# A change to a kernel

A Trainium2 kernel in raw Bass. Each change is traced through the code before it is run; then its result is given, and at the end why.

## The inputs

From the reference program:

~~~python
D_MODEL = 1024
BATCH = 1
SEQ = 512
DEPTH = 1
D_POOL = D_MODEL // 2
POOL_WINDOWS = (2, 4, 8, 16)
N_POOL_GROUPS = len(POOL_WINDOWS)
POOL_GROUP_DIM = D_POOL // N_POOL_GROUPS
V_HEAD_DIM = 64
N_HEADS = (D_MODEL // 2) // V_HEAD_DIM
D_ATTN = N_HEADS * V_HEAD_DIM
D_MIX = D_POOL + D_ATTN
QK_NOPE_DIM = 64
QK_ROPE_DIM = 32
QK_DIM = QK_NOPE_DIM + QK_ROPE_DIM
Q_LORA_RANK = D_MODEL // 4
KV_LORA_RANK = D_MODEL // 8
ROPE_THETA = 10000.0
Q_BLOCK = 128
D_IN_PROJ = D_POOL + Q_LORA_RANK + KV_LORA_RANK + QK_ROPE_DIM
N_EXPERTS = 32
TOP_K = 4
D_EXPERT = D_MODEL
SWIGLU_ALPHA = 1.702
SWIGLU_LIMIT = 7.0
MOE_BLOCK = 128
RMS_EPS = 1e-6
H_A = 4
DK_A = 128
DV_A = 128
W_A = H_A * DV_A
CONV_W = 4
CHUNK = 64
H_B = 4
R_KV = 128
DV_B = 128
W_B = H_B * DV_B
H_IDX = 8
D_IDX = 64
TOPK_MAX = 256
N_BUCKETS = 32
MAX_EXACT = 16
MAX_DIST = 128
EPS = 1e-6
SPLITS = (3 * W_A, W_A, H_A, H_A, H_B * R_KV, R_KV, W_B, H_IDX * D_IDX, D_IDX, H_IDX)
D_IN = 3792
def setup_inputs(seed=0):
    out = dict(first_inputs(seed))
    for name, value in second_inputs(seed + 1).items():
        if name != "x":
            out[name + "_2"] = value
    return out
def setup_inputs(seed=0):
    import zlib
    import numpy as np
    out = dict(_drawn_inputs(seed))
    spreads = {}
    factors = {'b_gate_up': 8.0,
     'b_down': 8.0,
     'b_ada_2': 4.433,
     'g_gdn_2': 14.35,
     'g_kv_2': 8.0,
     'rel_bias_2': 2.917,
     'g_post_2': 3.882}
    for name, (base, spread) in spreads.items():
        noise = np.random.default_rng([zlib.crc32(name.encode()), seed]).standard_normal(out[name].shape)
        drawn = base * np.exp(spread * noise) if base else spread * noise
        out[name] = __import__('jax').numpy.asarray(drawn.astype(out[name].dtype))
    for name, factor in factors.items():
        out[name] = (out[name] * factor).astype(out[name].dtype)
    return out
~~~

## The kernel

This version passes the check below. Parts that the changes do not touch are left out, as marked.

~~~python
import math
from contextlib import ExitStack
import numpy as np
import concourse.bass as bass
from concourse import mybir
P = 128
F32, BF16, F16 = mybir.dt.float32, mybir.dt.bfloat16, mybir.dt.float16
F32R = mybir.dt.float32r
I32, U32 = mybir.dt.int32, mybir.dt.uint32
ALU = mybir.AluOpType
ACT = mybir.ActivationFunctionType
AX = mybir.AxisListType.X
S, D = 512, 1024
T, KT = S // P, D // P
# ... lines 15 to 32 left out
HA, HB, HI, DI = 4, 4, 8, 64
# ... lines 34 to 54 left out
def constants():
# ... lines 56 to 75 left out
    levels = np.zeros((P, 9 * P), np.float32)
    levels[:, 7 * P:8 * P] = part + free == P - 1
    levels[:, 8 * P:] = np.where(part <= free, 0.0, NEG)
    for n in range(7):
# ... lines 80 to 82 left out
        levels[:, n * P:(n + 1) * P] = put_at
# ... lines 84 to 89 left out
    return c, levels, onehot
class Place:
    def __init__(self, base, at, end):
        self.base, self.at, self.end = base, at, end
# ... lines 94 to 114 left out
def build(nc, a, out):
    with ExitStack() as ctx:
        sems, stages = {}, []
        def sig(name):
            if name not in sems:
                sems[name] = nc.alloc_semaphore(f"{name}_{len(stages)}")
            return sems[name]
        def retire(kept=""):
            done = [n for n in sems if not (kept and n.startswith(kept))]
            nc.clear_and_free_semaphores([sems.pop(n) for n in done])
            nc.all_engine_barrier()
            stages.append(len(done))
        ring = ctx.enter_context(nc.sbuf_tensor("ring", [P, RING], F32))
        rest = ctx.enter_context(nc.sbuf_tensor("rest", [P, REST], F32))
        base = {"ring": nc.sbuf_base - 4 * (RING + REST), "rest": nc.sbuf_base - 4 * REST}
        def rounded(name, where, at, n):
            return nc.alloc_sbuf_tensor_at(name, [P, n], F32R, offset=base[where] + 4 * at)[:]
        assert RAW + 2 * EARLY == CHUNKS
        places = [("ring", at) for at in range(RAW * 2048, RING, 2048)]
        places += [("rest", at) for at in range(PARTS_AT, PARTS_END, 2048)]
        parts = [rounded(f"part{n}", where, at, 2048) for n, (where, at) in enumerate(places)]
        hi = parts[0:EARLY] + parts[2 * EARLY:EARLY + PARTS]
        lo = parts[EARLY:2 * EARLY] + parts[EARLY + PARTS:]
        bank = [ctx.enter_context(nc.psum_tensor(f"bank{n}", [P, 512], F32)) for n in range(8)]
        keep = Place(rest, 0, REST)
        m = {"hi": hi, "lo": lo, "ring": ring, "rest": rest, "rounded": rounded, "bank": bank, "sig": sig}
        m["results"] = [ring[:, at + n * D:at + (n + 1) * D] for at in (RAW * 2048, (RAW + EARLY) * 2048) for n in range(4)]
        m["hT"] = ring[:, 12288:16384].rearrange("p (k n) -> p k n", k=KT)
        m["xg"] = ring[:, 20480:24576].rearrange("p (t d) -> p t d", t=T)
        m["x"] = keep.take(T, D)
        m["con"] = keep.take(NCON)
        m["vecT"] = keep.take(P)
        m["mod_scale"] = keep.take(KT)
        m["mod_shift"] = keep.take(KT)
        m["gate_row"] = keep.take(D)
        m["ident_b"] = keep.take(P, dt=BF16)
        m["ones_b"] = keep.take(P, dt=BF16)
        m["strict_b"] = keep.take(P, dt=BF16)
        m["negmask_b"] = keep.take(P, dt=BF16)
        m["slot"] = keep.take(T, E + 2)
        m["gates"] = keep.take(T, TOPK)
        m["dest"] = keep.take(T, TOPK, dt=I32)
        m["extra"] = keep.take(4 * MAX_EXTRA)
        m["extra_i"] = keep.take(2 * MAX_EXTRA + 2, dt=I32)
        m["first_free"] = keep.at
        m["gateT"] = keep.take(T, P, parts=E)
        m["b_down"] = keep.take(D, parts=E)
        m["free"] = keep.at
        m["x_dram"] = nc.dram_tensor("x_rows", [S, D], F32, kind="Internal").ap()
        m["h2_dram"] = nc.dram_tensor("h2_rows", [S, D], F32, kind="Internal").ap()
        m["y_dram"] = nc.dram_tensor("expert_rows", [(E - 1) * P, D], F32, kind="Internal").ap()
        m["bias_dram"] = nc.dram_tensor("bias_by_distance", [HB, S + P], F32, kind="Internal").ap()
        m["late_end"] = m["first_free"] + 9 * D
        m["f"] = expert_places(m, Place(rest, m["free"], PARTS_AT))
        first_block(nc, a, m)
        retire(("chunk_loaded", "rows_loaded", "x_stored"))
        experts(nc, a, m)
        retire("slot_loaded")
        second_block(nc, a, m, out)
def con(m, name, n, parts=P):
    return m["con"][0:parts, CON[name]:CON[name] + n]
def col(m, name, n=0, parts=P):
    at = VEC[name] + n
    return m["vecT"][0:parts, at:at + 1]
class Chain:
    def __init__(self, eng, sem):
        self.eng, self.sem, self.n = eng, sem, 0
    def link(self, ins):
        self.n += 1
        ins.then_inc(self.sem, 1)
        self.eng.wait_ge(self.sem, self.n)
def newton(nc, chain, y, v, tmp):
    chain.link(nc.vector.scalar_tensor_tensor(out=tmp, in0=v, scalar=-0.5, in1=y, op0=ALU.mult, op1=ALU.mult))
    chain.link(nc.vector.tensor_tensor(tmp, tmp, y, ALU.mult))
    return nc.vector.scalar_tensor_tensor(out=y, in0=tmp, scalar=1.5, in1=y, op0=ALU.add, op1=ALU.mult)
def first_block(nc, a, m):
    sig, bank, ring, rest, x = m["sig"], m["bank"], m["ring"], m["rest"], m["x"]
    keep = Place(rest, m["first_free"], REST)
    ident, ones = con(m, "ident", P), con(m, "ones", P)
    ident_b, negmask_b, ones_b, strict_b = m["ident_b"], m["negmask_b"], m["ones_b"], m["strict_b"]
    link_v, link_a, link_p = sig("A_vector_own"), sig("A_scalar_own"), sig("A_pool_own")
    head = Place(ring, 0, 8 * 2048)
    xn = head.take(T, D)
    hT = head.take(KT, S)
    w_swap = head.take(2, 2 * P)
    w_q, w_qr = head.take(2, H1 * NOPE), head.take(2, H1 * ROPE)
    w_pool = head.take(GROUPS, P)
    qT = xn.rearrange("p a b -> p (a b)").rearrange("p (h s) -> p h s", h=H1)
    kT = hT
    tail = Place(ring, 8 * 2048, RING)
    w_in = tail.take(KT, D_IN1)
    w_out = ring[:, 8 * 2048:RING].rearrange("p (k n) -> p k n", k=KT)
    late = Place(rest, keep.at, REST)
    acc, w_ada = late.take(3 * D), late.take(2, 3 * D)
    probs, probsT = keep.take(2, S), keep.take(2, S)
    rope_c, rope_s = keep.take(S), keep.take(S)
# ... lines 211 to 264 left out
    count, one_e = (room.take(E) for _ in range(2))
    gsum, ginv = room.take(T), room.take(T)
    SCALE = QK ** -0.5
# ... lines 268 to 276 left out
    with nc.Block() as block:
        @block.sync
        def _(sp):
# ... lines 280 to 295 left out
            for name, src in rows:
                sp.dma_start(vec[VEC[name]:VEC[name] + src.shape[0], :], src).then_inc(sig("vec_loaded"), 16)
# ... lines 298 to 302 left out
            for k in range(2):
                src = a["w_q_b"][0, k * P:(k + 1) * P, :].rearrange("p (h c) -> p h c", h=H1)
                sp.dma_start(w_q[:, k, :].rearrange("p (h c) -> p h c", h=H1), src[:, :, 0:NOPE]).then_inc(sig("w_q_loaded"), 16)
                sp.dma_start(w_qr[:, k, :].rearrange("p (h c) -> p h c", h=H1), src[:, :, NOPE:QK]).then_inc(sig("w_q_loaded"), 16)
            src = a["w_kv_b"][0].rearrange("p (h c) -> p h c", h=H1)
            sp.dma_start(w_k.rearrange("p (h c) -> p h c", h=H1), src[:, :, 0:NOPE]).then_inc(sig("w_kv_loaded"), 16)
            sp.dma_start(w_v.rearrange("p (h c) -> p h c", h=H1), src[:, :, NOPE:P]).then_inc(sig("w_kv_loaded"), 16)
# ... lines 310 to 339 left out
        def _(pool):
# ... lines 341 to 346 left out
            for k in range(2):
                src = w_qr[:, k, :].rearrange("p (h c) -> p h c", h=H1)
                dst = w_swap[:, k, :].rearrange("p (h c) -> p h c", h=H1)
                nc.gpsimd.tensor_copy(dst[:, :, 0:16], src[:, :, 16:32])
                ins = nc.gpsimd.tensor_copy(dst[:, :, 16:32], src[:, :, 0:16])
# ... lines 352 to 387 left out
        def _(act):
# ... lines 389 to 458 left out
            for i in range(N_ATT):
# ... lines 460 to 462 left out
                nc.scalar.activation(probs[:, i % 2, 0:keys(i)], bank[i % 2][:, 0:keys(i)], ACT.Exp,
                                     bias=rowmax[:, i:i + 1], scale=SCALE,
# ... lines 465 to 975 left out
def load_chunk(sp, a, m, e, c, slot, name="chunk_loaded"):
    dst = raw_slot(m, slot)
    if c < 8:
        src = a["w_gate_up"][0, e].rearrange("(k p) n -> p k n", p=P)[:, c, :]
    else:
        src = a["w_down"][0, e].rearrange("(k p q) n -> p k (q n)", p=P, q=2)[:, c - 8, :]
    sp.dma_start(dst, src).then_inc(m["sig"](f"{name}{c}"), 16)
# ... lines 983 to 1040 left out
        at = keep.align(LINE, LINE // 2)
# ... lines 1042 to 1054 left out
    keep.at = m["late_end"]
# ... lines 1056 to 1073 left out
def experts(nc, a, m):
    sig, bank, ring = m["sig"], m["bank"], m["ring"]
# ... lines 1076 to 1095 left out
    with nc.Block() as block:
        @block.sync
        def _(sp):
# ... lines 1099 to 1103 left out
            def store_rows(e):
                sp.wait_ge(sig("y_ready"), e + 3)
                sp.dma_start(m["y_dram"][bass.ts(e, P), :], y).then_inc(sig("y_stored"), 16)
# ... lines 1107 to 1147 left out
        def _(pool):
# ... lines 1149 to 1166 left out
            for n in range(T * TOPK):
# ... lines 1168 to 1172 left out
                pool.indirect_dma_start(out=m["results"][n % 8], out_offset=None, in_=m["y_dram"],
                                        in_offset=bass.IndirectOffsetOnAxis(ap=m["dest"][:, n // TOPK, n % TOPK:n % TOPK + 1].bitcast(U32), axis=0)).then_inc(sig(f"result_loaded{n}"), 16)
# ... lines 1175 to 1279 left out
        def _(pe):
# ... lines 1281 to 1333 left out
            def biases(i):
                for g in range(4):
                    nc.tensor.matmul(bank[g][:], pick[0:96, bass.ds(i, 1)].broadcast_to([96, P]), b_gu[0:96, g * 512:(g + 1) * 512], start=False, stop=False, skip_group_check=True)
# ... lines 1337 to 1439 left out
        def _(dve):
# ... lines 1441 to 1448 left out
            def list_of(e):
                for t in range(T):
                    ins = V.tensor_scalar(hot[:, t, :], iota, m["slot"][:, t, bass.ds(e, 1)], None, ALU.is_equal)
# ... lines 1452 to 1575 left out
def gather_rows(pool, m, f):
    return pool.indirect_dma_start(out=f["xg"], out_offset=None, in_=m["h2_dram"],
                                   in_offset=bass.IndirectOffsetOnAxis(ap=f["index"].bitcast(U32), axis=0))
# ... lines 1579 to 1581 left out
    sig, A, xn, c = m["sig"], nc.scalar, m["f"]["xn"], slice(t, t + 1)
# ... lines 1583 to 1588 left out
    sig, V, c = m["sig"], nc.vector, slice(t, t + 1)
# ... lines 1590 to 1593 left out
    sig, c = m["sig"], slice(t, t + 1)
# ... lines 1595 to 1601 left out
    sig = m["sig"]
# ... lines 1603 to 1606 left out
    sig = m["sig"]
# ... lines 1608 to 1610 left out
    sig, xn = m["sig"], m["f"]["xn"]
# ... lines 1612 to 1617 left out
            ins = nc.tensor.transpose(m["bank"][SUM_BANKS[2 * t + h]][:, (k % 4) * P:(k % 4 + 1) * P], xn[t][:, k * P:(k + 1) * P], con(m, "ident", P))
        ins.then_inc(sig(pre + "hT_turned"), 1)
def act_turned(nc, act, m, pre, t):
    act.wait_ge(m["sig"](pre + "hT_turned"), 2 * t + 1)
    for k in range(4):
        ins = nc.scalar.activation(m["hT"][:, k, t * P:(t + 1) * P], m["bank"][SUM_BANKS[2 * t]][:, k * P:(k + 1) * P], ACT.Identity, bias=m["mod_shift"][:, k:k + 1], scale=m["mod_scale"][:, k:k + 1])
# ... lines 1624 to 1631 left out
    at = GROUPS2[n // 2] + 256 * (n % 2)
# ... lines 1633 to 1637 left out
def extra_expert(eng, m, j):
    return eng.value_load(m["extra_i"][0:1, bass.ds(j, 1)], min_val=0, max_val=E - 1)
def wait_all_else(eng, m):
    sig = m["sig"]
# ... lines 1642 to 1648 left out
    sig, f = m["sig"], m["f"]
# ... lines 1650 to 1663 left out
    sig, f = m["sig"], m["f"]
# ... lines 1665 to 1674 left out
    sig, bank, f = m["sig"], m["bank"], m["f"]
# ... lines 1676 to 1702 left out
def extra_pe(nc, pe, m, n):
    sig, bank, ring, f, ident = m["sig"], m["bank"], m["ring"], m["f"], con(m, "ident", P)
# ... lines 1705 to 1707 left out
    with pe.If(n > 0):
        wait_all_else(pe, m)
        with pe.Fori(0, n) as j:
# ... lines 1711 to 1724 left out
            for h in range(2):
                for g in range(2):
                    o = g * DE + h * 512
                    nc.tensor.matmul(bank[2 * h + g][:], m["pick"][0:96, bass.ds(e, 1)].broadcast_to([96, P]), m["b_gu"][0:96, o:o + 512], start=True, stop=False, skip_group_check=True)
# ... lines 1729 to 1762 left out
def extra_dve(nc, dve, m, n):
    sig, bank, f, iota, x = m["sig"], m["bank"], m["f"], con(m, "iota", P), m["x"]
# ... lines 1765 to 1767 left out
    with dve.If(n > 0):
        wait_all_else(dve, m)
        with dve.Fori(0, n) as j:
            e = extra_expert(dve, m, j)
            for t in range(T):
                ins = V.tensor_scalar(hot[:, t, :], iota, m["extra"][:, bass.ds(j, 1)], m["slot"][:, t, bass.ds(e, 1)], ALU.add, ALU.is_equal)
# ... lines 1774 to 1787 left out
            for t in range(T):
                ins = V.tensor_scalar(hot_gate[:, t, :], hot[:, t, :], f["total"][:, t, bass.ds(e, 1)], None, ALU.mult)
# ... lines 1790 to 1808 left out
def second_block(nc, a, m, out):
    sig, bank, ring, rest, x = m["sig"], m["bank"], m["ring"], m["rest"], m["x"]
# ... lines 1811 to 1837 left out
    levels, w_uv = tables.take(9, P), tables.take(HB, P)
    keep.align(LINE)
    z_a, at_z_b = keep.take(HA, S), keep.at
    z_b = keep.take(HB, S)
    iqT = z_b
    over_rows = Place(rest, m["first_free"], m["first_free"] + 4 * D + LINE)
    q_bT = over_rows.take(HB, S)
# ... lines 1845 to 1858 left out
    bias = keep.take(HB, S)
# ... lines 1860 to 1872 left out
    bucket_rows, rel_bias, bias_row = before_z[0:BUCKETS, 0:S + P], before_z[0:BUCKETS, S + P:S + P + HB], before_z[0:HB, D:D + S + P]
# ... lines 1874 to 1877 left out
    diff, decay_row = early[0] + [inverseT[:, 2], inverseT[:, 3]], early[1] + [inverse[:, 2], inverse[:, 3]]
    ob = [part.rearrange("p (h n) -> p h n", h=HB) for part in (var, inv)]
    o_square, o_var, o_scale = taps[:, :, 0:S], s1, s2
    SCALE_B = P ** -0.5
    N_B = T * HB
    def heads(b):
        return bank[b][:].rearrange("p (h n) -> p h n", h=HA)
    OUT_BANKS = (2, 3, 6, 7)
    INDEX_BANKS = (2, 3, 5, 0)
    def tiles_before(n):
        return 2 * n + 1 if n else 0
    mix_hi = m["rounded"]("mix_hi", "rest", at_bias, HB * S).rearrange("p (h n) -> p h n", h=HB)
    mix_lo = m["rounded"]("mix_lo", "rest", at_z_b, HB * S).rearrange("p (h n) -> p h n", h=HB)
    w_out_hi = m["rounded"]("w_out_hi", "rest", (m["first_free"] + LINE - 1) // LINE * LINE, 4 * D).rearrange("p (k n) -> p k n", k=4)
    w_out_lo = m["rounded"]("w_out_lo", "ring", 4 * 4096 + 2 * D, 4 * D).rearrange("p (k n) -> p k n", k=4)
    late_hi = m["rounded"]("late_hi", "rest", at_ik, 3 * D).rearrange("p (k n) -> p k n", k=3)
    first_hi = m["rounded"]("first_hi", "rest", at_tables, D)
    late_lo = m["rounded"]("late_lo", "ring", 4 * 4096, 2 * D).rearrange("p (k n) -> p k n", k=2)
    first_lo = m["rounded"]("first_lo", "ring", 4 * 4096 + 6 * D, 2 * D).rearrange("p (k n) -> p k n", k=2)
    DELTA_ROWS = (2, 3, 0, 1)
    delta_hi = {2: late_hi[:, 0, :], 3: late_hi[:, 1, :], 0: first_hi, 1: late_hi[:, 2, :]}
    delta_lo = {2: late_lo[:, 0, :], 3: late_lo[:, 1, :], 0: first_lo[:, 0, :], 1: first_lo[:, 1, :]}
    mixT_hi = [m["rounded"](f"mixT_hi{t}", "rest", at, HA * P).rearrange("p (h n) -> p h n", h=HA)
               for t, at in enumerate((at_probsT, at_probsT + S, at_ik + 3 * D, at_last))]
    mixT_lo = m["rounded"]("mixT_lo", "ring", 3 * 4096, HA * S).rearrange("p (h n) -> p h n", h=HA)
    def w_out_rows(k):
        return w_out[:, (k - 2) % KT, :]
    with nc.Block() as block:
        @block.sync
        def _(sp):
            sp.dma_start(w_small[:, :, 0:72], a["w_in_2"][0, :, 3720:3792].rearrange("(k p) n -> p k n", p=P)).then_inc(sig("w_small_loaded"), 16)
            sp.dma_start(w_small[:, :, 72:80], a["w_in_2"][0, :, 2048:2056].rearrange("(k p) n -> p k n", p=P)).then_inc(sig("w_small_loaded"), 16)
            sp.dma_start(w_small[:, :, 80:208], a["w_in_2"][0, :, 2568:2696].rearrange("(k p) n -> p k n", p=P)).then_inc(sig("w_small_loaded"), 16)
            sp.dma_start(g_kv, a["g_kv_2"].partition_broadcast(P)).then_inc(sig("g_kv_loaded"), 16)
            sp.dma_start(a_log, a["a_log_2"].partition_broadcast(P)).then_inc(sig("decay_loaded"), 16)
            sp.dma_start(dt_bias, a["dt_bias_2"].partition_broadcast(P)).then_inc(sig("decay_loaded"), 16)
            sp.dma_start(bucket_rows, a["buckets"]).then_inc(sig("buckets_loaded"), 16)
            sp.dma_start(rel_bias, a["rel_bias_2"]).then_inc(sig("buckets_loaded"), 16)
            def next_half(n):
                sp.wait_ge(sig("tile_done"), tiles_before(n - 2))
                load_columns(sp, a, m, n).then_inc(sig(f"slot_loaded{n % 3}"), 16)
            sp.wait_ge(sig("bias_row_ready"), 1)
# ... lines 1920 to 1926 stand in the diff
            sp.dma_start(levels, a["levels"].rearrange("p (n c) -> p n c", n=9)).then_inc(sig("levels_loaded"), 16)
            sp.dma_start(w_uv, a["w_uv_2"][0].rearrange("h r d -> r h d")).then_inc(sig("w_uv_loaded"), 16)
            for n in range(3, 2 * len(GROUPS2)):
                next_half(n)
            sp.wait_ge(sig("chunks_ready"), T)
            sp.wait_ge(sig("qg_ready"), T)
            sp.wait_ge(sig("kv_turned"), T)
            for k in (2, 3, 4, 5, 6, 7, 0, 1):
                if k == 0:
                    sp.wait_ge(sig("inverseT_last"), T)
                sp.dma_start(w_out_rows(k), a["w_out_2"][0, k * P:(k + 1) * P, :]).then_inc(sig("w_out_loaded"), 16)
            for t in range(T):
                sp.wait_ge(sig("x_out"), t + 1)
                sp.dma_start(out[0, t * P:(t + 1) * P, :], x[:, t, :]).then_inc(sig("out_stored"), 16)
            sp.wait_ge(sig("out_stored"), 16 * T)
        @block.gpsimd
        def _(pool):
            chain = Chain(pool, sig("D_pool_own"))
            pool.wait_ge(sig("half_ready"), 1)
            def root_of(v, y):
                return nc.gpsimd.tensor_tensor(y, v, half.broadcast_to([P, v.shape[1]]), ALU.pow)
            pool.wait_ge(sig("var_ready"), 1)
            root_of(ssv, ssi).then_inc(sig("ckv_root"), 1)
            nc.gpsimd.memset(qkvT[:, :, 0:3], 0.0)
            nc.gpsimd.memset(taps[:, 0, 0:3], 0.0)
            nc.gpsimd.memset(taps[:, 1, 0:3], 0.0).then_inc(sig("taps_zero"), 1)
            pool.wait_ge(sig("qk_var_ready"), 1)
            nc.gpsimd.tensor_tensor(k_scale, qk_var[:, :, 4:8], half.unsqueeze(2).broadcast_to([P, T, 4]), ALU.pow).then_inc(sig("qk_root"), 1)
            def step(i):
                n, t = i // T, i % T
                if n == 0:
                    pool.wait_ge(sig("LT_ready"), t + 1)
                if 2 <= i < T + 2:
                    pool.wait_ge(sig("joined"), i - 1)
                elif i >= 2:
                    pool.wait_ge(sig("cross_done"), i - 1 - T)
                nc.gpsimd.tensor_tensor(step_L[:, i % 2], LT[:, t], repeat(levels[:, n, :], HA), ALU.mult).then_inc(sig("step_ready"), 1)
            def sum_bias(j):
                t, h = j // HB, j % HB
                n = (t + 1) * P
# ... lines 1967 to 1973 stand in the diff
            pool.wait_ge(sig("levels_loaded"), 16)
            for i in range(T):
                step(i)
            sum_bias(0)
            sum_bias(1)
            step(T)
            step(T + 1)
            for i in range(T, 7 * T):
                if i + 2 < 7 * T:
                    step(i + 2)
                if i - T + 2 < N_B:
                    sum_bias(i - T + 2)
            for t in range(T):
                pool.wait_ge(sig("o_var_ready"), t + 1)
                nc.gpsimd.tensor_tensor(o_scale[:, t, :], o_var[:, t, :], half.broadcast_to([P, HA]), ALU.pow).then_inc(sig("o_root"), 1)
            for t in range(T):
                pool.wait_ge(sig("post_var"), t + 1)
                root_of(ssv[:, t:t + 1], ssi[:, t:t + 1]).then_inc(sig("post_root"), 1)
        @block.scalar
        def _(act):
            chain = Chain(act, sig("D_scalar_own"))
            A = nc.scalar
            for t in range(T):
                ins = A.activation(x[:, t, :], m["xg"][:, t, :], ACT.Copy, scale=m["scale_x"][:, t:t + 1])
            ins.then_inc(sig("x_normed"), 1)
            def make_hi(n):
                act.wait_ge(sig(f"slot_loaded{n % 3}"), 16 * (n // 3 + 1))
                if n >= 2:
                    act.wait_ge(sig("tile_done"), tiles_before(n - 1))
                A.activation(w_hi[n % 2], halves[n % 3], ACT.Copy).then_inc(sig("w_hi_ready"), 1)
            def copy_iq(n):
                i = n + 1 if n else 0
                act.wait_ge(sig("tile_done"), i + 1)
                A.activation(iqT[:, n, :], bank[i % 2][:], ACT.Copy).then_inc(sig("tile_read"), 1)
            act.wait_ge(sig("x_normed"), 1)
            for n in range(2):
                A.activation(hT_hi[n], hT[:, 4 * n:4 * n + 4, :], ACT.Copy).then_inc(sig("hT_hi_ready"), 1)
            copy_iq(0)
            make_hi(0)
            make_hi(1)
            act.wait_ge(sig("tile_done"), 2)
            A.activation(ikT[0:64, :], bank[1][0:64, :], ACT.Copy)
            A.activation(ikT[64:128, :], bank[1][0:64, :], ACT.Copy).then_inc(sig("tile_read"), 1)
            act.wait_ge(sig("bias_row_done"), 1)
            A.activation(bias_row[:, 0:S], bank[7][0:HB, :], ACT.Copy)
            A.activation(bias_row[:, S:S + P], bank[6][0:HB, 0:P], ACT.Copy).then_inc(sig("bias_row_ready"), 1)
# ... lines 2020 to 2023 left out
            for t in range(T):
                src = bank[6 + t // 3][:, (t % 3) * 144 + 16:(t % 3) * 144 + 144]
                ins = A.activation(square[:, 0, t * P:(t + 1) * P], src, ACT.Square, accum_out=ss[:, t:t + 1])
# ... lines 2027 to 2037 left out
            A.activation(ckvT, bank[4][:], ACT.Copy).then_inc(sig("ckvT_ready"), 1)
# ... lines 2039 to 2046 left out
                    act.wait_ge(sig("relu_read"), i - 1)
                A.activation(relu[:, i % 2, 0:n], bank[INDEX_BANKS[i % 4]][:, 0:n], ACT.Relu).then_inc(sig("relu_ready"), 1)
            act.wait_ge(sig("taps_zero"), 1)
            def tail_of(n):
                act.wait_ge(sig("conv_ready"), n + 1)
                act.wait_ge(sig("relu_read"), 3 * HI)
                A.activation(relu[:, n % 2, :], qkvT[:, n, :], ACT.Sigmoid).then_inc(sig("conv_sigm"), 1)
                if n < 8:
                    act.wait_ge(sig("silu_ready"), n + 1)
                    if n >= 2:
                        act.wait_ge(sig("qk_summed"), n - 1)
                    A.activation(square[:, n % 2, :], qkvT[:, n, :], ACT.Square).then_inc(sig("qk_squared"), 1)
            for n in range(12):
                act.wait_ge(sig("tile_done"), 6 + n)
                if n >= 2:
                    act.wait_ge(sig("conv_ready"), n - 1)
                A.activation(taps[:, n % 2, 3:S + 3], bank[(5 + n) % 2][:], ACT.Copy)
                A.activation(qkvT[:, n, 3:S], bank[(5 + n) % 2][:, 0:S - 3], ACT.Copy, scale=col(m, "conv", n)).then_inc(sig("tile_read"), 1)
                if n % 2:
                    make_hi(4 + n // 2)
                tail_of(n)
            def exp_diff(t):
                act.wait_ge(sig("diff_ready"), t + 1)
                chain.link(A.activation(diff[t], diff[t], ACT.Exp))
                act.wait_ge(sig("scales_ready"), 1)
                for h in range(HA):
                    ins = A.activation(diff[t][:, h, :], diff[t][:, h, :], ACT.Copy, scale=k_gain[:, t, h:h + 1])
                ins.then_inc(sig("decay_ready"), 1)
            def exp_rows(t):
                A.activation(decay_row[t], heads(2 + t), ACT.Exp).then_inc(sig("decay_row_ready"), 1)
            for n in range(12):
                i = 17 + n
                act.wait_ge(sig("tile_done"), i + 1)
                dst = (z_a, z_b, q_bT)[n // 4][:, n % 4, :]
                if n == 0:
                    act.wait_ge(sig("bias_stored"), 16)
                A.activation(dst, bank[i % 2][:], ACT.Copy).then_inc(sig("tile_read"), 1)
                if n % 2 and 10 + n // 2 < 2 * len(GROUPS2):
                    make_hi(10 + n // 2)
                if n < 8:
                    if n >= 2:
                        act.wait_ge(sig("z_ready"), n - 1)
# ... lines 2089 to 2098 stand in the diff
                    A.activation(gl, gl, ACT.Exp)
                    A.activation(egl, egl, ACT.Exp).then_inc(sig("eg_ready"), 1)
                if 5 <= n <= 8:
                    exp_diff(n - 5)
                    exp_rows(n - 5)
            def scale_k(t):
                act.wait_ge(sig("kv_turned"), t + 1)
                act.wait_ge(sig("kv_scales"), 1)
                for h in range(HA):
                    A.activation(wT[:, t, h, :], heads(6)[:, h, :], ACT.Copy, scale=eg[:, t, h:h + 1])
                    ins = A.activation(kg[:, t, h, :], heads(6)[:, h, :], ACT.Copy, scale=egl[:, t, h:h + 1])
                ins.then_inc(sig("kg_ready"), 1)
            for t in range(T - 1):
                scale_k(t)
            def copy_cross(i):
                act.wait_ge(sig("cross_done"), i + 1 - T)
                act.wait_ge(sig("joined"), i - 1)
                A.activation(cross[:, i % 2], bank[0][:].rearrange("p (h n) -> p h n", h=HA), ACT.Copy).then_inc(sig("cross_ready"), 1)
            def exp_probs(j):
                n = (j // HB + 1) * P
                act.wait_ge(sig("rowmax_ready"), j + 1)
                if j >= 2:
                    act.wait_ge(sig("probs_turned"), j - 1)
                A.activation(probs[:, j % 2, 0:n], logits[:, j % 2, 0:n], ACT.Exp, bias=rowmax[:, j:j + 1], accum_out=rowsum[:, j:j + 1]).then_inc(sig("probs_exp"), 1)
            def copy_probsT(j):
                n = (j // HB + 1) * P
                act.wait_ge(sig("probs_turned"), j + 1)
                if j >= 2:
                    act.wait_ge(sig("weighed"), j - 1)
                A.activation(probsT[:, j % 2, 0:n], bank[6][:, 0:n], ACT.Copy).then_inc(sig("probsT_ready"), 1)
            def copy_ob(t):
                act.wait_ge(sig("weighed"), HB * (t + 1))
                if t >= 2:
                    act.wait_ge(sig("uv_done"), t - 1)
                A.activation(ob[t % 2], heads(7), ACT.Copy).then_inc(sig("ob_ready"), 1)
            def split_out(n):
                act.wait_ge(sig("w_out_loaded"), 16 * 6)
                act.wait_ge(sig("b_logits_done"), N_B)
                A.activation(w_out_hi[:, 2 * n:2 * n + 2, :], w_out[:, 2 + 2 * n:4 + 2 * n, :], ACT.Copy).then_inc(sig("w_out_hi_ready"), 1)
            def split_mix():
                act.wait_ge(sig("b_gated"), T)
# ... lines 2140 to 2148 left out
            for i in range(T, 7 * T):
# ... lines 2150 to 2157 left out
                if 2 <= j < N_B + 2 and (j - 2) % HB == HB - 1:
                    copy_ob((j - 2) // HB)
# ... lines 2160 to 2201 left out
        def _(pe):
            M = nc.tensor
            def tile(i, w, c0, n):
                if i >= 2:
                    pe.wait_ge(sig("tile_read"), i - 1)
                for k in range(KT):
                    ins = M.matmul(bank[i % 2][0:n, :], w[:, k, c0:c0 + n], hT[:, k, :], start=(k == 0), stop=(k == KT - 1))
                ins.then_inc(sig("tile_done"), 1)
            def split_tile(n, c):
# ... lines 2211 to 2215 left out
                for k in range(KT):
                    for w, h in ((w_hi[n % 2], hT_hi), (w_lo[n % 3], hT_hi), (w_hi[n % 2], hT_lo)):
                        ins = M.matmul(bank[i % 2][:], w[:, k, o], h[k // 4][:, k % 4, :], start=(k == 0 and h is hT_hi and w is w_hi[n % 2]), stop=(k == KT - 1 and h is hT_lo))
# ... lines 2219 to 2222 left out
            tile(1, w_small, 0, DI)
            pe.wait_ge(sig("buckets_loaded"), 32)
            M.matmul(bank[7][0:HB, :], rel_bias, bucket_rows[:, 0:S], start=True, stop=True)
            M.matmul(bank[6][0:HB, 0:P], rel_bias, bucket_rows[:, S:S + P], start=True, stop=True).then_inc(sig("bias_row_done"), 1)
            pe.wait_ge(sig("bias_row_ready"), 1)
            for t in range(T):
                o = bank[6 + t // 3][:, (t % 3) * 144:(t % 3) * 144 + 144]
                for k in range(KT):
                    ins = M.matmul(o, hT[:, k, t * P:(t + 1) * P], w_small[:, k, DI:208], start=(k == 0), stop=(k == KT - 1), skip_group_check=True)
                if t >= 2:
                    ins.then_inc(sig("small_done"), 1)
            split_tile(0, 1)
            split_tile(1, 0)
            pe.wait_ge(sig("ckv_ready"), 1)
            for q in range(T):
                ins = M.transpose(bank[4][:, q * P:(q + 1) * P], ckv[:, q, :], ident)
            ins.then_inc(sig("ckv_turned"), 1)
            split_tile(1, 1)
            pe.wait_ge(sig("tile_read"), 5)
            for i in range(3 * HI):
                t, h = 1 + i // HI, i % HI
                r = slice(64 * (h % 2), 64 * (h % 2) + 64)
                if i >= 4:
                    pe.wait_ge(sig("relu_ready"), i - 3)
                M.matmul(bank[INDEX_BANKS[i % 4]][:, 0:(t + 1) * P], iqT[r, h // 2, t * P:(t + 1) * P], ikT[r, 0:(t + 1) * P], start=True, stop=True).then_inc(sig("index_done"), 1)
            pe.wait_ge(sig("small_ready"), 1)
            def qk_sum(n):
                pe.wait_ge(sig("qk_squared"), n + 1)
                for t in range(T):
                    at = 8 * t + n
                    ins = M.matmul(bank[7][:, at:at + 1], square[:, n % 2, t * P:(t + 1) * P], ones[:, 0:1], start=True, stop=True, skip_group_check=True)
                ins.then_inc(sig("qk_summed"), 1)
            for n in range(12):
                if n == 1:
                    pe.wait_ge(sig("relu_ready"), 3 * HI)
                split_tile(2 + n // 2, n % 2)
                if 2 <= n <= 9:
                    qk_sum(n - 2)
            def sum_g():
                pe.wait_ge(sig("g_ready"), 1)
                pe.wait_ge(sig("ckv_ready"), 1)
# ... lines 2264 to 2278 stand in the diff
                    ins = M.matmul(bank[2 + t][:, o], g[:, t, h:h + 1].broadcast_to([P, P]), upper, start=True, stop=True, skip_group_check=True)
                ins.then_inc(sig("rows_done"), 1)
            def chunk_scores(t):
                c = slice(t * P, (t + 1) * P)
                if t:
                    pe.wait_ge(sig("chunks_ready"), t)
                for h in range(HA):
                    o = slice(h * P, (h + 1) * P)
                    M.matmul(bank[0][:, o], qkvT[:, 4 + h, c], qkvT[:, 4 + h, c], start=True, stop=True, skip_group_check=True)
                    ins = M.matmul(bank[1][:, o], qkvT[:, 4 + h, c], qkvT[:, h, c], start=True, stop=True, skip_group_check=True)
                ins.then_inc(sig("kk_done"), 1)
            def turn_kv(t):
                c = slice(t * P, (t + 1) * P)
                if t:
                    pe.wait_ge(sig("kg_ready"), t)
                    pe.wait_ge(sig("v_scaled"), t)
                for h in range(HA):
                    o = slice(h * P, (h + 1) * P)
                    M.transpose(bank[6][:, o], qkvT[:, 4 + h, c], ident)
                    ins = M.transpose(bank[7][:, o], qkvT[:, 8 + h, c], ident)
                ins.then_inc(sig("kv_turned"), 1)
            for n in range(12):
                split_tile(8 + n // 2, n % 2)
                if n == 0:
# ... lines 2303 to 2310 stand in the diff
            def turn_step(t):
                pe.wait_ge(sig("step_ready"), t + 1)
                if t >= 2:
                    pe.wait_ge(sig("inverse_step"), t - 1)
                for h in range(HA):
                    ins = M.transpose(bank[2 + t % 2][:, h * P:(h + 1) * P], step_L[:, t % 2, h, :], ident)
                ins.then_inc(sig("joined"), 1)
            def turn_inverse(i):
                pe.wait_ge(sig("inverse_step"), i + 1)
                if i >= 2:
                    pe.wait_ge(sig("inverseT_step"), i - 1)
                for h in range(HA):
                    ins = M.transpose(bank[4 + i % 2][:, h * P:(h + 1) * P], inverse[:, i % T, h, :], ident)
                ins.then_inc(sig("inverse_turned"), 1)
            def cross_of(i):
                t = i % T
                if i > T:
                    pe.wait_ge(sig("cross_ready"), i - T)
                pe.wait_ge(sig("step_ready"), i + 1)
                pe.wait_ge(sig("inverse_step"), i - T + 1)
                for h in range(HA):
                    ins = M.matmul(bank[0][:, h * P:(h + 1) * P], step_L[:, i % 2, h, :], inverse[:, t, h, :], start=True, stop=True, skip_group_check=True)
                ins.then_inc(sig("cross_done"), 1)
            def b_logits(j):
                t, h = j // HB, j % HB
                if j:
                    pe.wait_ge(sig("logits_ready"), j)
                if j >= HB + 3:
                    pe.wait_ge(sig("b_gated"), (j - 3) // HB)
                M.matmul(bank[1][:, 0:(t + 1) * P], q_bT[:, h, t * P:(t + 1) * P], ckvT[:, 0:(t + 1) * P], start=True, stop=True).then_inc(sig("b_logits_done"), 1)
            def b_turn(j):
                pe.wait_ge(sig("probs_ready"), j + 1)
                if j:
                    pe.wait_ge(sig("probsT_ready"), j)
                for k in range(j // HB + 1):
                    ins = M.transpose(bank[6][:, k * P:(k + 1) * P], probs[:, j % 2, k * P:(k + 1) * P], ident)
                ins.then_inc(sig("probs_turned"), 1)
            def b_weigh(j):
                t, h = j // HB, j % HB
                pe.wait_ge(sig("probsT_ready"), j + 1)
                if h == 0 and t:
                    pe.wait_ge(sig("ob_ready"), t)
                for k in range(t + 1):
                    ins = M.matmul(bank[7][:, h * P:(h + 1) * P], ckv[:, k, :], probsT[:, j % 2, k * P:(k + 1) * P], start=(k == 0), stop=(k == t), skip_group_check=True)
                ins.then_inc(sig("weighed"), 1)
            def b_values(t, j):
                pe.wait_ge(sig("ob_ready"), t + 1)
                pe.wait_ge(sig("logits_ready"), min(j + 1, N_B))
# ... lines 2359 to 2365 stand in the diff
            turn_step(0)
            turn_kv(1)
            chunk_scores(2)
            turn_step(1)
            turn_inverse(0)
            turn_kv(2)
            chunk_scores(3)
            turn_step(2)
            turn_inverse(1)
            turn_kv(3)
            turn_step(3)
            pe.wait_ge(sig("chunks_ready"), T)
            pe.wait_ge(sig("ckvT_ready"), 1)
            pe.wait_ge(sig("w_uv_loaded"), 16)
            for i in range(T, 7 * T):
                j = i - T
                cross_of(i)
                if j < N_B:
                    b_logits(j)
                if i > T:
                    join(nc, pe, m, i - 1, cross, inverseT)
                if i - 2 < 6 * T:
                    turn_inverse(i - 2)
                if j == 1:
                    pe.wait_ge(sig("kg_ready"), T)
                if 1 <= j <= N_B:
                    b_turn(j - 1)
                if j == 2:
                    pe.wait_ge(sig("v_scaled"), T)
                if 2 <= j < N_B + 2:
                    b_weigh(j - 2)
                if 3 <= j < N_B + 3 and (j - 3) % HB == HB - 1:
                    b_values((j - 3) // HB, j)
            join(nc, pe, m, 7 * T - 1, cross, inverseT)
            def uw(t):
                pe.wait_ge(sig("inverseT_last"), t + 1)
                if t >= 2:
                    pe.wait_ge(sig("u_ready"), t - 1)
                    pe.wait_ge(sig("wT_ready"), t - 1)
                for h in range(HA):
                    o = slice(h * P, (h + 1) * P)
                    M.matmul(bank[2 + t % 2][:, o], inverseT[:, t, h, :], u_sb[:, t, h, :], start=True, stop=True, skip_group_check=True)
                    ins = M.matmul(bank[6 + t % 2][:, o], wT[:, t, h, :], inverseT[:, t, h, :], start=True, stop=True, skip_group_check=True)
# ... lines 2409 to 2414 left out
            def delta_before(t):
                pe.wait_ge(sig("state_ready"), t)
                pe.wait_ge(sig("wT_ready"), t + 1)
                for h in range(HA):
                    ins = M.matmul(bank[0][:, h * P:(h + 1) * P], wT[:, t, h, :], state[t][:, h, :], start=True, stop=True, skip_group_check=True)
                ins.then_inc(sig("ws_done"), 1)
            def delta_gain(t):
                wait_v_new(t)
                for h in range(HA):
                    ins = M.matmul(bank[1][:, h * P:(h + 1) * P], kg[:, t, h, :], v_new[t][:, h, :], start=True, stop=True, skip_group_check=True)
                ins.then_inc(sig("gain_done"), 1)
            def delta_outputs(t):
# ... lines 2427 to 2430 left out
                for h in range(HA):
                    o = slice(h * P, (h + 1) * P)
                    if t:
                        M.matmul(bank[4][:, o], state[t][:, h, :], qgT[:, t, h, :], start=True, stop=False, skip_group_check=True)
                    ins = M.matmul(bank[4][:, o], v_new[t][:, h, :], AT[:, t, h, :], start=(t == 0), stop=True, skip_group_check=True)
                ins.then_inc(sig("o_done"), 1)
            def o_sums(t):
# ... lines 2438 to 2440 left out
                for h in range(HA):
                    ins = M.matmul(bank[5][:, h:h + 1], o_square[:, t % 2, h * P:(h + 1) * P], ones[:, 0:1], start=True, stop=True, skip_group_check=True)
                ins.then_inc(sig("o_summed"), 1)
            def o_rows(t):
                pe.wait_ge(sig("o_root"), t + 1)
                for h in range(HA):
                    ins = M.matmul(bank[5][:, h * P:(h + 1) * P], o_scale[:, t, h:h + 1].broadcast_to([P, P]), ident, start=True, stop=True, skip_group_check=True)
                ins.then_inc(sig("o_rows_done"), 1)
            def mix(t, c):
# ... lines 2450 to 2454 left out
                for k in range(4):
                    for mix_part, w in ((mix_hi, w_out_hi), (mix_hi, w_out_lo), (mix_lo, w_out_hi)):
                        M.matmul(b[:], mix_part[:, k, o], w[:, k, cols], start=(k == 0 and mix_part is mix_hi and w is w_out_hi), stop=False, skip_group_check=True)
                pe.wait_ge(sig("mixT_lo_ready"), t + 1)
                for n, k in enumerate(DELTA_ROWS):
                    pe.wait_ge(sig("delta_lo_ready"), n + 1)
                    M.matmul(b[:], mixT_hi[t][:, k, :], delta_hi[k][:, cols], start=False, stop=False, skip_group_check=True)
                    M.matmul(b[:], mixT_hi[t][:, k, :], delta_lo[k][:, cols], start=False, stop=False, skip_group_check=True)
                    ins = M.matmul(b[:], mixT_lo[:, k, o], delta_hi[k][:, cols], start=False, stop=(n == 3), skip_group_check=True)
# ... lines 2464 to 2497 left out
        def _(dve):
# ... lines 2499 to 2518 left out
            for q in range(T):
                src = bank[6 + q // 3][:, (q % 3) * 144 + 16:(q % 3) * 144 + 144]
                ins = V.scalar_tensor_tensor(out=ckv[:, q, :], in0=src, scalar=ssi[:, q:q + 1], in1=g_kv, op0=ALU.mult, op1=ALU.mult)
# ... lines 2522 to 2591 left out
            def diff_of(t):
                dve.wait_ge(sig("rows_done"), t + 1)
                for h in range(HA):
                    ins = V.scalar_tensor_tensor(out=diff[t][:, h, :], in0=heads(2 + t)[:, h, :], scalar=gc[:, t, h:h + 1], in1=levels[:, 8, :], op0=ALU.subtract, op1=ALU.min)
# ... lines 2596 to 2600 left out
            for n in range(8):
# ... lines 2602 to 2618 left out
                if n == 4:
                    dve.wait_ge(sig("levels_loaded"), 16)
# ... lines 2621 to 2635 left out
            for t in range(T):
# ... lines 2637 to 2642 left out
                dve.wait_ge(sig("decay_row_ready"), t + 1)
# ... lines 2644 to 2654 left out
            def logits_of(j):
                n = (j // HB + 1) * P
# ... lines 2657 to 2664 left out
            def probs_of(j):
                n = (j // HB + 1) * P
# ... lines 2667 to 2674 left out
            for i in range(T, 7 * T + 1):
# ... lines 2676 to 2682 left out
                if 3 <= j < N_B + 3 and (j - 3) % HB == HB - 1:
                    gate_b((j - 3) // HB)
# ... lines 2685 to 2772 left out
    sig, bank = m["sig"], m["bank"]
# ... lines 2774 to 2794 left out
def kernel(**inputs):
# ... lines 2796 to 2801 left out
    table, levels, onehot = constants()
    for name, value in [(n, inputs[n]) for n in INPUTS] + [("constants", table), ("levels", levels), ("buckets", onehot)]:
        v = _np.ascontiguousarray(value)
        arrays[f"in_{name}"] = v
        aps[name] = nc.dram_tensor(f"in_{name}", v.shape, _mybir.dt.from_np(v.dtype), kind="ExternalInput").ap()
    out = nc.dram_tensor("out_x", (1, S, D), F32, kind="ExternalOutput").ap()
    build(nc, aps, out)
    return _run(nc, [arrays], core_ids=[0]).results[0]["out_x"]
~~~

## The check

Each version is built for the chip and then run in the instruction-level simulator with its race detector on. The run must end, and the outputs must be finite and agree with the reference within bounds. A version can fail by a data race, a semaphore race, a deadlock, NaN or inf, wrong values, a read of memory that it has not written, or a refusal by the build. The simulator fills memory that was never written with NaN and refuses most reads of bytes that still belong to an earlier tile.

## Change 1, to the kernel above

~~~diff
--- before.py
+++ after.py
@@ -1920,7 +1920,7 @@
             sp.dma_start(m["bias_dram"], bias_row).then_inc(sig("bias_stored"), 16)
             sp.wait_ge(sig("bias_stored"), 16)
             for h in range(HB):
-                src = bass.AP(m["bias_dram"].tensor, h * (S + P), [[1, P], [1, S]])
+                src = bass.AP(m["bias_dram"].tensor, h * (S + P) + P - 1, [[-1, P], [1, S]])
                 sp.dma_start(bias[:, h, :], src).then_inc(sig("bias_loaded"), 16)
             sp.wait_ge(sig("small_done"), 2)
             sp.wait_ge(sig("tile_done"), 2)
@@ -1967,7 +1967,7 @@
                 if j >= 2:
                     pool.wait_ge(sig("logits_ready"), j - 1)
                 else:
-                    pool.wait_ge(sig("bias_turned"), HB)
+                    pool.wait_ge(sig("bias_loaded"), 64)
                     pool.wait_ge(sig("chosen"), 3)
                 mask = negmask if t == 0 else score[t]
                 nc.gpsimd.tensor_tensor(bias_sum[:, j % 2, 0:n], bias[:, h, 3 * P - t * P:3 * P - t * P + n], mask, ALU.add).then_inc(sig("bias_sum_ready"), 1)
@@ -2089,10 +2089,6 @@
                     act.wait_ge(sig("tile_read"), i + 1)
                     act.wait_ge(sig("qk_summed"), 8)
                     A.activation(square[:, n % 2, :], dst, ACT.Sigmoid).then_inc(sig("z_sigm"), 1)
-                if n == 10:
-                    for h in range(HB):
-                        act.wait_ge(sig("bias_done"), h + 1)
-                        A.activation(bias[:, h, :], bank[4 + h % 2][:], ACT.Copy).then_inc(sig("bias_turned"), 1)
                 if n == 4:
                     act.wait_ge(sig("gc_ready"), 1)
                     A.activation(eg, gc, ACT.Exp)
@@ -2264,15 +2260,6 @@
                 for t in range(T):
                     M.matmul(bank[6][:, 4 * t:4 * t + 4], upper, g[:, t, :], start=True, stop=True, skip_group_check=True)
                 M.matmul(bank[6][:, 16:32], ones, g.rearrange("p t h -> p (t h)"), start=True, stop=True, skip_group_check=True).then_inc(sig("gc_done"), 1)
-            def turn_bias():
-                pe.wait_ge(sig("levels_loaded"), 16)
-                pe.wait_ge(sig("bias_loaded"), 64)
-                pe.wait_ge(sig("ckvT_ready"), 1)
-                pe.wait_ge(sig("decay_row_ready"), T)
-                for h in range(HB):
-                    if h >= 2:
-                        pe.wait_ge(sig("bias_turned"), h - 1)
-                    M.matmul(bank[4 + h % 2][:], levels[:, 7, :], bias[:, h, :], start=True, stop=True).then_inc(sig("bias_done"), 1)
             def chunk_rows(t):
                 for h in range(HA):
                     o = slice(h * P, (h + 1) * P)
@@ -2303,8 +2290,6 @@
                     sum_g()
                 if 3 <= n <= 6:
                     chunk_rows(n - 3)
-                if n == 10:
-                    turn_bias()
             pe.wait_ge(sig("tile_read"), 29)
             pe.wait_ge(sig("silu_ready"), 12)
             pe.wait_ge(sig("gc_ready"), 1)
@@ -2359,7 +2344,8 @@
                 for h in range(HB):
                     ins = M.matmul(bank[1][:, h * P:(h + 1) * P], w_uv[:, h, :], ob[t % 2][:, h, :], start=True, stop=True, skip_group_check=True)
                 ins.then_inc(sig("uv_done"), 1)
-            pe.wait_ge(sig("bias_turned"), HB)
+            pe.wait_ge(sig("decay_row_ready"), T)
+            pe.wait_ge(sig("ckvT_ready"), 1)
             chunk_scores(0)
             turn_kv(0)
             chunk_scores(1)
~~~

### Trace

1. The hunks, in order.
 - SP: the DRAM source AP of the four `bias` loads changes from offset `h * (S + P)`, steps `[[1, P], [1, S]]`, to offset `h * (S + P) + P - 1`, steps `[[-1, P], [1, S]]`.
 - Pool: `sum_bias` for j = 0, 1 waits `bias_loaded` 64 where it waited `bias_turned` 4.
 - ACT: the n == 10 block goes. It waited `bias_done`, read banks 4 and 5, wrote `bias` and incremented `bias_turned`.
 - PE: `turn_bias` goes, with its waits on `levels_loaded`, `bias_loaded`, `ckvT_ready` and `decay_row_ready`, and its writes to banks 4 and 5.
 - PE: its call at n == 10 goes.
 - PE: before `chunk_scores(0)`, `bias_turned` HB becomes `decay_row_ready` T and `ckvT_ready` 1.

2. Are the values the same? The old load gave `bias[p, c] = row[p + c]`. `levels[:, 7 * P:8 * P] = part + free == P - 1` is one only at p = 127 - m, so the old matmul left out[m, c] = row[127 - m + c]. The new load gives row[127 - p + c] directly. At p = 0, c = 0 both are row[127]; at p = 64, c = 10 both are row[73]; at p = 127, c = 511 both are row[511]. The values match, with no matmul rounding added.

3. Is the new source in bounds? `bias_dram` is [4, 640]. For h = 0 the lowest element is 127 - 127 = 0 and the highest is 127 + 511 = 638, below 640. For h = 3 the range is 1920 to 2558, inside 2560. Every element lies in its own head's row, and all of them are written by `sp.dma_start(m["bias_dram"], bias_row)`. SP waits `bias_stored` 16 before reading, the full count that the Trainium skill's DMA page requires when one DMA reads what another wrote.

4. Is a step of -1 legal for this DMA? The negative step is on the source's outer dimension, in DRAM, where no partition rule applies. The SBUF side is `bias[:, h, :]`, a plain partition dimension of 128 with 512 contiguous floats. The last source dimension has step 1, so each run is 2048 bytes and there are 128 runs per DMA, far from the descriptor limit. Source runs overlap, which the skill permits: a source may repeat. The Trainium skill does not state whether the DGE or the builder takes a negative DRAM step. The SBUF page reports a backward row step in an engine read, which shows only that such patterns can be expressed. This remains open as a possible refusal.

5. Does `bias_loaded` 64 prove all four loads? Each adds 16, four loads give 64, and nothing printed adds more. An intermediate mix of DMA completions cannot reach 64 before all have finished. Pool therefore reads `bias` after every byte has landed. Trips j = 0 and j = 1 carry the wait; j = 2 and up to 15 follow in Pool's own queue and wait `logits_ready` j - 1. The slice start is 384 - 128t with n = 128(t + 1): 384 to 512 for t = 0 and 0 to 512 for t = 3, inside 512.

6. `bias_turned` also told Pool that ACT had reached n = 10. Can `bias_sum` now be written while its bytes are still used by earlier work? The call `sum_bias(0)` follows `step(0)` to `step(3)`. `step(2)` waits `joined` 1 and `step(3)` waits `joined` 2. `joined` comes from PE's `turn_step`, which stands after `pe.wait_ge(sig("tile_read"), 29)`. Counting `tile_read`: five up to the index copies, 12 from the first loop and 12 from the second, so 29 is ACT's n = 11 copy. Pool is thus still behind ACT's n = 10.

7. PE banks at the new boundary. `chunk_scores(0)` writes banks 0 and 1; their last readers are the tile copies, covered by `tile_read` 29. `turn_kv` writes banks 6 and 7, covered by the retained `gc_ready` wait and by later ACT progress; the remaining DVE reads lie in omitted lines that the removal does not alter. `turn_step(0)` and `(1)` write banks 2 and 3. `exp_rows(t)` reads `heads(2 + t)`, banks 2 to 5, and `decay_row_ready` 4 covers all four reads. DVE's `diff_of` reads the same banks, and ACT waited `diff_ready` t + 1 in `exp_diff` before `exp_rows`, so DVE's reads are covered through the same semaphore.

8. `turn_inverse(0)` and `(1)` write banks 4 and 5. Their former last reader was ACT's bias copy, now gone. The readers before it include `exp_rows(2)`, `exp_rows(3)` and the `ckvT` copy of bank 4, closed by the two new waits. In the n = 10 trip of PE the removed matmuls leave only `split_tile`, which uses banks 0 and 1.

9. Can the new waits hang? ACT raises `decay_row_ready` at n = 5, 6, 7, 8, needing `rows_done` from PE's `chunk_rows` at n = 3 to 6. PE reaches those trips with tile waits only, and the old PE waited for the same count of 4 at the earlier n = 10 point. `ckvT_ready` is raised before the relu work. ACT loses waits only. SP's loads do not depend on the removed pieces.

10. Did `levels_loaded` on PE protect a direct read? Its only printed direct PE read of `levels` was index 7, now removed. `turn_step` reads `step_L`, produced by Pool after `pool.wait_ge(sig("levels_loaded"), 16)`. DVE keeps its own wait at n == 4.

11. Is `bias` storage reused too early? `mix_hi` is placed at `at_bias`. `split_mix` waits `b_gated` T, which descends from all logits, each needing `bias_sum_ready`, so Pool has finished reading. The DMA writes are ordered before through `bias_loaded`. On the front side, the DMA writes `bias` at the same place in SP's queue as before, so no new early writer appears. ACT and PE accesses to it only disappear.

12. Leftover names: no printed line still waits `bias_turned` or `bias_done`. A wait in omitted lines would hang, but none is visible.

13. Weighing. The riskiest new access is the reversed DRAM read; steps 2 and 3 close its values and bounds, and `pool.wait_ge(sig("bias_loaded"), 64)` closes its ordering. The ordering lost with the PE and ACT blocks is carried by `tile_read` 29 and `decay_row_ready` T. The remaining risk is a build refusal of the negative step, which no printed line or skill rule supports. The forecast is that the version passes.

Verdict before the run: it passes the check (chance of passing: 77 in 100).

### Result

The version was refused by the build.

~~~text
ValueError: I-4573: neuron-cc cannot compile the DMA traced at kernel.py:1924. Its source access pattern on bias_by_distance is [[-1, 128], [1, 512]] ([step, count] in elements, after Bass reshaped it to match the other side), starting at element 127. Dim 0 has a step of -1, and only a later dim may step backwards through DRAM. Issue one DMA for each step of dim 0, or copy in forward order and reorder afterwards (a matmul with a flipped identity reverses the partitions of finite values).
  line 2795, in kernel: return _run(nc, [arrays], core_ids=[0]).results[0]["out_x"]
~~~

## Trying a fix

The build refuses the DMA at kernel.py:1924 because dim 0 of its source, [[-1, 128], [1, 512]] from element 127, steps backwards through DRAM. The changed `src` line set that off: `P - 1` is the 127 and the message shows head 0. Step 4 left this refusal open and step 13 discounted it. The values are right, since partition p needs row[127 - p + c]. A repair can reach them with a positive first step. If DRAM holds 128 copies of each 640-element row, partition p can read copy p from 127 - p, at 640p + 127 - p = 127 + 639p. The step becomes 639, with no flip on PE. The store repeats its source for the copies. The four loads share this line, and no other printed reversed DMA needs mending.

~~~diff
--- before.py
+++ after.py
@@ -164,5 +164,5 @@
         m["h2_dram"] = nc.dram_tensor("h2_rows", [S, D], F32, kind="Internal").ap()
         m["y_dram"] = nc.dram_tensor("expert_rows", [(E - 1) * P, D], F32, kind="Internal").ap()
-        m["bias_dram"] = nc.dram_tensor("bias_by_distance", [HB, S + P], F32, kind="Internal").ap()
+        m["bias_dram"] = nc.dram_tensor("bias_by_distance", [HB, P, S + P], F32, kind="Internal").ap()
         m["late_end"] = m["first_free"] + 9 * D
         m["f"] = expert_places(m, Place(rest, m["free"], PARTS_AT))
@@ -1918,8 +1918,8 @@
                 load_columns(sp, a, m, n).then_inc(sig(f"slot_loaded{n % 3}"), 16)
             sp.wait_ge(sig("bias_row_ready"), 1)
-            sp.dma_start(m["bias_dram"], bias_row).then_inc(sig("bias_stored"), 16)
+            sp.dma_start(m["bias_dram"], bias_row.unsqueeze(1).broadcast_to([HB, P, S + P])).then_inc(sig("bias_stored"), 16)
             sp.wait_ge(sig("bias_stored"), 16)
             for h in range(HB):
-                src = bass.AP(m["bias_dram"].tensor, h * (S + P) + P - 1, [[-1, P], [1, S]])
+                src = bass.AP(m["bias_dram"].tensor, h * P * (S + P) + P - 1, [[S + P - 1, P], [1, S]])
                 sp.dma_start(bias[:, h, :], src).then_inc(sig("bias_loaded"), 16)
             sp.wait_ge(sig("small_done"), 2)
~~~

Both source steps are positive. The highest offset in a head is 127 + 127 * 639 + 511 = 81791, below 128 * 640 = 81920, and each read stays inside its own copy. The store still adds 16 and the loads 64, so every wait keeps its meaning. New risks are the zero step in the SBUF source of the store, a left-out use of `bias_dram`, and an ordering fault behind the refusal. A pass is likelier. Chance of passing: 80 in 100.

The patched version passed the check.

The run confirms that the build takes the forward step of 639 and the store's repeated SBUF source, and that the check passes; the patched version was not run on a chip. The patch cures the fault for the check and keeps the removal of the PE flip and the ACT copy. It gives up the small scratch tensor: `bias_by_distance` grows 128-fold. The worry over a left-out use of `bias_dram` was a guess that the pass did not bear out.

## Why change 1 failed

The rule comes from the message: in a DMA's DRAM access pattern "only a later dim may step backwards through DRAM". Bounds and values play no part. Before the change the load read the same tensor with `[[1, P], [1, S]]`, a forward step, and `turn_bias` reversed the partitions afterwards with `levels[:, 7, :]`.

On a chip. The build refuses this version, so no program exists and nothing reaches a chip.

The trace in hindsight. Step 4 asked the right question, whether a step of -1 is legal for this DMA, and left it open: "This remains open as a possible refusal." Step 13 then discounted it, so an unanswered question was treated as evidence of safety. The printed code did show the decisive shape: -1 is the step of the leading dimension, and the version being replaced took the trouble of a forward load plus a flipped-identity matmul. That detour was a sign that a direct backward read might not be available, though not a proof. Step 4 also cited the SBUF page's measured backward row step, rightly as weak evidence: it concerns a later dimension of a VectorE read of SBUF, not dim 0 of a DMA in DRAM.

The arithmetic in steps 2 and 3 holds, and the patched version reads the same row elements. Step 9's placing of `ckvT_ready` before the relu work agrees with the printed ACT order. Its statement that PE reaches trips 3 to 6 "with tile waits only" is false: `sum_g` at n == 0 also waits `g_ready` and `ckv_ready`. The change leaves those waits as they were, so the slip has no part in the refusal. The trace named no second fault, and the patched version's run showed none.

To carry over. When a DMA's access pattern steps backwards through DRAM, look at which dimension carries the negative step once the pattern is matched to the other side: the build refuses it on dim 0, and only a later dim may step backwards. An unresolved legality question about a new access pattern should weigh heavily in the forecast.
